# A change to a kernel

A Trainium2 kernel in raw Bass. Each change is traced through the code before it is run; then its result is given, and at the end why.

## The inputs

From the reference program:

~~~python
D_MODEL = 2048
BATCH = 1
SEQ = 256
DEPTH = 1
CHUNK = 64
EPS = 1e-6
M_HEADS = 4
M_DV = 256
M_DQK = 128
M_WIDTH = M_HEADS * M_DV
M_QK_WIDTH = M_HEADS * M_DQK
C_WIDTH = 1024
C_GROUPS = 8
C_KERNEL = 3
D_FF = 5504
F_KERNEL = 3
SPLIT_SIZES = (M_QK_WIDTH, M_QK_WIDTH, M_WIDTH, M_WIDTH, M_HEADS, M_HEADS,
               C_WIDTH, C_WIDTH, C_WIDTH, D_MODEL, D_MODEL)
IN_WIDTH = sum(SPLIT_SIZES)
F_GATE_OFFSET = 2 * M_QK_WIDTH + 2 * M_WIDTH + M_HEADS
N_META = 16
POOL_WIDTH = D_MODEL
POOL_WINDOWS = (2, 4, 8, 16)
POOL_GROUPS = len(POOL_WINDOWS)
POOL_GROUP_DIM = POOL_WIDTH // POOL_GROUPS
LRU_WIDTH = D_MODEL
LRU_HEAD_DIM = 256
LRU_HEADS = LRU_WIDTH // LRU_HEAD_DIM
CONV_WIDTH = 4
LRU_C = 8.0
D_FF_2 = 4 * D_MODEL
NORM_EPS = 1e-6
IN_SPLITS = (POOL_WIDTH,
             POOL_WIDTH + LRU_WIDTH,
             POOL_WIDTH + 2 * LRU_WIDTH,
             POOL_WIDTH + 2 * LRU_WIDTH + D_MODEL)
IN_COLS = POOL_WIDTH + 2 * LRU_WIDTH + 2 * D_MODEL
def setup_inputs(seed=0):
    out = dict(first_inputs(seed))
    for name, value in second_inputs(seed + 1).items():
        if name != "x":
            out[name + "_2"] = value
    return out
def setup_inputs(seed=0):
    import zlib
    import numpy as np
    out = dict(_drawn_inputs(seed))
    spreads = {}
    factors = {'mlstm_head_g': 8.0,
     'norm_ffn_g': 3.693,
     'ffn_conv_b': 3.738,
     'norm1_g_2': 5.058,
     'pool_scale_2': 18.8,
     'conv_b_2': 12.913,
     'gate_a_b_2': 200.0,
     'gate_x_b_2': 200.0,
     'norm2_g_2': 14.487,
     'final_g_2': 22.031}
    for name, (base, spread) in spreads.items():
        noise = np.random.default_rng([zlib.crc32(name.encode()), seed]).standard_normal(out[name].shape)
        drawn = base * np.exp(spread * noise) if base else spread * noise
        out[name] = __import__('jax').numpy.asarray(drawn.astype(out[name].dtype))
    for name, factor in factors.items():
        out[name] = (out[name] * factor).astype(out[name].dtype)
    return out
~~~

## The kernel

This version passes the check below. Parts that the changes do not touch are left out, as marked.

~~~python
import concourse.bass as bass
from concourse import mybir
from contextlib import ExitStack
F32 = mybir.dt.float32
F32R = mybir.dt.float32r
ALU = mybir.AluOpType
ACT = mybir.ActivationFunctionType
AX = mybir.AxisListType
ds = bass.ds
P = 128
D = 2048
T = 256
NT = D // P
META = 16
MAIN = 64
TM = META + T
GW = 4
# ... lines 18 to 26 stand in the diff
FF2_TILES = 64
LRU_TILES = NT
EPS = 1e-6
NEG = -1e30
class Phase:
    def __init__(self, name, groups, chunks, unroll=False):
        self.name, self.groups, self.chunks, self.unroll = name, groups, chunks, unroll
        self.bodies = groups // 2
        self.first, self.s, self.index = 0, 0, 0
MIXED = ("mix_p0", "mix_p1", "gates_0", "pool_gate_0", "mix_p2", "pool_gate_1", "gates_1", "pool_gate_2", "mix_p3",
         "pool_gate_3", "gates_2", "gelu_0", "gelu_1", "gates_3", "gelu_2", "gelu_3")
def plan():
    names = [
        ("qkvo", 6, 4), ("conv_in", 6, 4), ("mix_gate", 8, 4),
        ("branch_m", 4, 2), ("branch_c", 4, 2), ("out1", 4, 4),
        ("up_0", 8, 4), ("down_0", 4, 4), ("up_1", 8, 4), ("down_1", 4, 4),
        ("up_2", 4, 4), ("up_3", 2, 4), ("down_2", 4, 3),
        ("pool_in", 4, 4), ("lru_in", 4, 4),
    ]
    names += [(name, 0 if name.startswith("gates") else 1, 1 if name[:5] in ("gates", "mix_p") else 4)
              for name in MIXED]
    names += [("lru_gate", 4, 4), ("out2", 4, 4)]
    for q in range(4):
        names += [(f"mlp1_{q}", 4, 4), (f"mlp2_{q}", 4, 4)]
    unrolled = ("down_2", "lru_in", "pool_in", "up_3")
    phases, g, c = {}, 0, 0
    for name, groups, chunks in names:
        ph = Phase(name, groups, chunks, name in unrolled)
        ph.g0, ph.c0 = g, c
        g += groups
        if name in MIXED:
            ph.index = int(name[-1])
            ph.s = ph.g0 % 2 if groups else 0
            ph.g0 -= ph.s
            ph.c0 -= ph.s * chunks
            ph.first = 2 * ph.c0
# ... lines 63 to 69 stand in the diff
    [("norm_mix_g", 16), ("b_in_a", 24), ("b_in_b", 56), ("mlstm_head_g", 8), ("norm_ffn_g", 16)],
    [("ffn_conv_b", 86), ("conv_w", 24), ("norm_out_g", 16)],
    [("ffn_w0", 86), ("norm1_g_2", 16), ("pool_scale_2", 16)],
    [("ffn_w1", 86), ("conv_b_2", 16), ("norm2_g_2", 16)],
    [("ffn_w2", 86), ("lru_lambda_2", 16), ("final_g_2", 16)],
    [("conv_w_2", 64), ("gate_a_b_2", 16), ("gate_x_b_2", 16)],
]
COLUMN = {}
for _s, _rows in enumerate(STAGES):
    _at = 0
    for _name, _n in _rows:
        COLUMN[_name] = (_s * P + _at, _n)
        _at += _n
def build(nc, a, out):
    PH, GROUPS, CHUNKS = plan()
    ctx = ExitStack()
    with ctx:
        def sb(name, shape, dt=F32, stack=ctx):
            return stack.enter_context(nc.sbuf_tensor(name, shape, dt))
        sems = {}
        def sem(name):
# ... lines 91 to 98 stand in the diff
        hn = sb("hn", [P, NT, MAIN + 2 * T], F32R)
        with ExitStack() as early:
            heads = sb("heads", [P, 2 * NT, T], F32, early)
        act = sb("act", [P, NT, 2 * T], F32R)
        meta_lo = hn[:, :, MAIN - 2 * META:MAIN - META]
        cols = sb("cols", [P, len(STAGES) * P])
        ident = sb("ident", [P, P])
        ones = sb("ones", [P, P])
        eps = sb("eps", [P, 1])
        tiny = sb("tiny", [P, 1])
        scale = sb("scale", [P, TM])
        gain2 = sb("gain2", [P, NT])
        rms_out = sb("rms_out", [P, 2])
        sp8 = sb("sp8", [P, NT])
        work = sb("work", [P, 8752])
        with ExitStack() as early:
            lo2 = sb("lo2", [P, NT, TM], F32R, early)
        misc = sb("misc", [P, NT * TM])
        psum = ctx.enter_context(nc.psum_tensor("psum", [P, 8, 512], F32))
        def view(t, at, *shape):
            n = 1
            for s in shape:
                n *= s
            v = t[:, at:at + n]
            if len(shape) == 2:
                v = v.rearrange("p (a b) -> p a b", b=shape[1])
# ... lines 125 to 137 left out
        def over_tiles(row, n=GW):
            return row.unsqueeze(1).to_broadcast([P, n, row.shape[1]])
# ... lines 140 to 157 left out
        pool_v = view(work, 0, NT, TM)
        xc = view(work, 4400, NT, TM)
        out_nat = view(work, 0, 2, D)
        act_flat = act[:, :, :].rearrange("p a b -> p (a b)")
        xc_parts = [view(act_flat, 16 + j * GW * 2 * TM, GW, 2 * TM) for j in range(2)]
        lru_pad = [view(heads_flat, at, GW, TM + 3) for at in (0, 2192)]
        pool_sums = [view(heads_flat, 1100, GW, TM), xc[:, 12:16, :]]
        gy, gs = view(heads_flat, 4368, GW, T), view(heads_flat, 5392, GW, T)
        pool_row = (12, 8, 12, 12)
        AUX = (2, 3, 6, 7)
        rows3 = sb("rows3", [HEADS, 3, T])
        row_a, row_b, row_c = [rows3[:, j, :] for j in range(3)]
        logits = misc[0:2 * HEADS, 4096:4352]
        decay = view(misc, 0, HEADS, T + P)
        scores = view(misc, 1536, HEADS, T + P)
        num_sq = [view(misc, 3072 + 512 * j, 2, T) for j in range(2)]
        ccol = sb("ccol", [P, 2, HEADS])
        gate_b = sb("gate_b", [2 * HEADS, 1])
        z_q, i_q, a_q, w_q = [view(misc, j * GW * TM, GW, TM) for j in range(4)]
# ... lines 177 to 188 stand in the diff
            return w.rearrange("(k p) n -> p k n", p=P)
        W_in, W_in2 = by_tiles(a["w_in"]), by_tiles(a["w_in_2"][0])
        W_bm, W_bc = by_tiles(a["w_branch_m"]), by_tiles(a["w_branch_c"])
        W_o, W_o2 = by_tiles(a["w_out"]), by_tiles(a["w_out_2"][0])
        W_up, W_down = by_tiles(a["w_up"]), by_tiles(a["w_down"])
        W_m1, W_m2 = by_tiles(a["mlp_w1_2"][0]), by_tiles(a["mlp_w2_2"][0])
        W_pool = [by_tiles(a["pool_w_2"][0, g]) for g in range(4)]
        W_ga = a["gate_a_w_2"][0].rearrange("h (k p) n -> p (h k) n", p=P)
        W_gx = a["gate_x_w_2"][0].rearrange("h (k p) n -> p (h k) n", p=P)
        SOURCE = {
            "qkvo": (W_in, 0, 0), "conv_in": (W_in, 0, 3080), "mix_gate": (W_in, 0, 6152),
            "branch_m": (W_bm, 0, 0), "branch_c": (W_bc, 0, 0), "out1": (W_o, 0, 0),
            "down_0": (W_down, 0, 0), "down_1": (W_down, 16, 0), "down_2": (W_down, 32, 0),
            "lru_in": (W_in2, 0, D), "pool_in": (W_in2, 0, 0),
            "lru_gate": (W_in2, 0, 4 * D), "out2": (W_o2, 0, 0),
        }
        for q in range(4):
            SOURCE[f"mix_p{q}"] = (W_pool[q], 0, -q * NC)
            SOURCE[f"gelu_{q}"] = (W_in2, 0, 2 * D)
# ... lines 208 to 210 left out
        UP_FIRST = {"up_0": 0, "up_1": 16, "up_2": 32, "up_3": 40}
        def rows(src, r):
            return src.rearrange("(r p) -> r p", p=P)[0:r, :]
        COLUMN_ROWS = {
            "norm_mix_g": a["norm_mix_g"], "b_in_a": a["b_in"][0:GATE_COL], "b_in_b": a["b_in"][GATE_COL + 8:],
            "mlstm_head_g": a["mlstm_head_g"], "norm_ffn_g": a["norm_ffn_g"], "ffn_conv_b": a["ffn_conv_b"],
            "norm_out_g": a["norm_out_g"], "ffn_w0": a["ffn_conv_w"][0], "ffn_w1": a["ffn_conv_w"][1],
            "ffn_w2": a["ffn_conv_w"][2], "norm1_g_2": a["norm1_g_2"][0], "pool_scale_2": a["pool_scale_2"][0],
            "conv_b_2": a["conv_b_2"][0], "norm2_g_2": a["norm2_g_2"][0], "lru_lambda_2": a["lru_lambda_2"][0],
            "final_g_2": a["final_g_2"],
            "conv_w": a["conv_w"].rearrange("k (r p) -> (k r) p", p=P),
            "conv_w_2": a["conv_w_2"][0].rearrange("k (r p) -> (k r) p", p=P),
            "gate_a_b_2": a["gate_a_b_2"][0].rearrange("h (r p) -> (h r) p", p=P),
            "gate_x_b_2": a["gate_x_b_2"][0].rearrange("h (r p) -> (h r) p", p=P),
        }
        def load_stage(eng, s, done):
            at = 0
            for name, n in STAGES[s]:
                src = COLUMN_ROWS[name]
                if len(src.shape) == 1:
                    src = rows(src, n)
                eng.dma_start(stage[at:at + n, s, :], src).then_inc(sem(done), 16)
                at += n
# ... lines 234 to 247 stand in the diff
            return 2 * ph.c0 + HB(ph) * i + loc if isinstance(i, int) else loc
        def nothing(j, ph, i, s):
            pass
        def follow(left, j):
            step, ph, i, s = left
            step(j, ph, i, s)
        def packed(s, tiles=GW):
            return psum[:, 4 * s:4 * s + 2, :].rearrange("p b (c t) -> p (b c) t", t=T)[:, 0:tiles, :]
        def stream(eng, ph, split, step, left, first=None, final=None, each=None):
            n = HB(ph) // 2
            end = ph.bodies - 1
            def body(i, left, first, at_end):
                for s in range(2):
                    for k in range(n):
                        if isinstance(i, int) and 2 * ph.c0 + 2 * n * i + s * n + k == 0:
                            pass
                        elif not isinstance(i, int) or not last_of_all(ph, i, AHEAD + s * n + k):
                            split(ph, i, AHEAD + s * n + k)
                        if first:
                            first(s * n + k)
# ... lines 268 to 274 left out
            left = body(0, left, first, end == 0)
# ... lines 276 to 284 left out
        def stream_one(ph, split, step, left, hook=None):
            n = HB(ph) // 2
            for k in range(n):
                split(ph, 0, AHEAD + ph.s * n + k)
                if hook:
                    hook(k)
                for j in (k + 1,) if k < n - 1 else range(n, STEPS):
                    follow(left, j)
            left = (step, ph, 0, ph.s)
            follow(left, 0)
            return left
        def finish(left):
            for j in range(1, STEPS):
                follow(left, j)
            return (nothing, None, 0, 0)
        STAGE_DMAS = sum(len(r) for r in STAGES[1:])
        STEPS = 8
        MIDDLE = 3
        NORM_SQUARES = {0: 4, 1: 8, 2: 16, 3: 20, 4: 24}
        @block.sync
        def _(sp):
            def load_x(q):
                sp.dma_start(x_nat[:, :, q * 512:(q + 1) * 512],
# ... lines 308 to 318 stand in the diff
                if ph.name.startswith("up"):
                    tiles = 3 if ph.name == "up_3" else GW
                    first = UP_FIRST[ph.name] * P + s * FF_TILES * P
                    w, k0, c_first = W_up, 0, first
                    column, n = c_first + i * NC, tiles * P
                else:
                    w, k0, c_first = SOURCE[ph.name]
                    column, n = c_first + ((2 * i + s) if ph.name not in MIXED else ph.index) * NC, NC
                for j in range(nch):
                    if ph.name == "qkvo" and body == 0 and s == 0:
                        load_x(j)
                    kt = min(CK, w.shape[1] - k0 - CK * j)
                    cl = s * nch + j
                    load(ph.c0 + per_body * i + cl, ph.first // 2 + cl + (body * per_body if ph.unroll else 0), NC,
# ... lines 333 to 343 stand in the diff
                    for i in range(ph.bodies):
                        for s in range(2):
                            load_group(ph, i, i, s)
                            if ph.name == "qkvo" and i == 0 and s == 0:
                                for later in range(1, len(STAGES)):
                                    load_stage(sp, later, "stage_loaded")
                else:
                    with sp.Fori(0, ph.bodies) as i:
                        for s in range(2):
                            load_group(ph, 0, i, s)
            for t in range(2):
                for half in range(2):
                    c = slice(half * D // 2, (half + 1) * D // 2)
                    for e in ("even", "odd"):
                        sp.wait_ge(sem(f"out_copied_{e}"), 2 * t + half + 1)
                    sp.dma_start(out[0, t * P:(t + 1) * P, c], out_nat[:, t, c]).then_inc(sem("out_stored"), 16)
            sp.wait_ge(sem("out_stored"), 64)
        @block.gpsimd
        def _(pool):
# ... lines 363 to 377 left out
        def _(pe):
            mm = nc.tensor.matmul
            pe.sem_inc(half_used, 1)
# ... lines 381 to 393 left out
            def turn_stage(s, bank, at):
                nr = sum(n for _, n in STAGES[s])
# ... lines 396 to 401 left out
            def norm_total(n, rows=1):
                pe.wait_ge(sem("squares_summed"), NORM_SQUARES[n])
                for src in range(rows):
                    for q in range(4):
                        last = mm(psum[:, 6, src * T:(src + 1) * T], ones[:, 0:P], (part, part2)[src][:, q, :],
                                  start=(q == 0), stop=(q == 3))
                last.then_inc(sem("norm_total"), 1)
            def group(ph, i, s, body, rhs, kts, tiles=GW, waits=(), middle=None, each=None):
# ... lines 410 to 412 left out
                for k in range(nh):
                    if k % 2 == 0 and k // 2 < len(waits):
                        pe.wait_ge(*waits[k // 2])
                    hl = ph.first + s * nh + k + (body * 2 * nh)
                    pe.wait_ge(lo_ready, 2 * ph.c0 + (2 * nh) * i + s * nh + k + 1)
                    hi = whi[:, hl % SLOTS, :].rearrange("p (k n) -> p k n", n=NC)
                    lo = wlo[:, hl % SLOTS, :].rearrange("p (k n) -> p k n", n=NC)
                    for kk in range(2):
                        kt = 2 * k + kk
                        if kt >= kts:
                            continue
                        both = rhs(kt)
                        first, end = kt == 0, kt == kts - 1
                        for m in range(tiles):
# ... lines 427 to 431 left out
                            else:
                                mm(o, hi[:, kk, w], both[:, 0, :], start=first and m % 2 == 0, stop=False)
# ... lines 434 to 436 left out
                    last.then_inc(half_used, 1)
# ... lines 438 to 441 left out
            def group_wide(ph, i, s, body, waits=(), middle=None):
# ... lines 443 to 445 left out
                for k in range(nh):
# ... lines 447 to 449 left out
                    pe.wait_ge(lo_ready, 2 * ph.c0 + (2 * nh) * i + s * nh + k + 1)
                    hi = whi[:, hl % SLOTS, :].rearrange("p (k n) -> p k n", n=NC)
                    lo = wlo[:, hl % SLOTS, :].rearrange("p (k n) -> p k n", n=NC)
                    for kk in range(2):
                        kt = 2 * k + kk
                        for m in range(GW):
                            o = psum[:, 4 * s + m, 0:TM]
                            w = slice(m * P, (m + 1) * P)
                            mm(o, hi[:, kk, w], hn[:, kt, MAIN - META:MAIN + T], start=(kt == 0), stop=False)
                            mm(o, hi[:, kk, w], lo2[:, kt, :], start=False, stop=False)
                            last = mm(o, lo[:, kk, w], hn[:, kt, MAIN - META:MAIN + T], start=False, stop=(kt == NT - 1))
                    last.then_inc(half_used, 1)
                    if middle and k == MIDDLE:
                        middle()
            def run(name, rhs, kts=NT, tiles=(GW, GW), waits=(), middle=None, freed=None, each=None):
                ph = PH[name]
                def body(i, number, first):
                    for s in range(2):
                        if first and s == 1 and freed:
                            pe.wait_ge(*freed)
                        m = middle if first and s == 0 else None
                        w = waits if first and s == 0 else ()
# ... lines 472 to 487 left out
            def from_hn(kt):
                return hn[:, kt, MAIN:MAIN + 2 * T].rearrange("p (a t) -> p a t", t=T)
# ... lines 490 to 498 left out
            def gate_logits():
                pe.wait_ge(sem("gates_scaled"), 1)
                pe.wait_ge(sem("x_copied"), 8)
                for kt in range(NT):
                    last = mm(psum[0:8, 3, 0:T], wif[:, kt, :], h[:, kt, :], start=(kt == 0), stop=(kt == NT - 1))
# ... lines 504 to 611 left out
            from_act = lambda kt: act[:, kt, :].rearrange("p (a t) -> p a t", t=T)
            run("branch_m", from_act, kts=8, waits=[(sem("hm_split"), 1), (sem("hm_split"), 2)])
            run("branch_c", lambda kt: from_act(8 + kt), kts=8, waits=[(sem("conv_split"), 1), (sem("conv_split"), 2)])
# ... lines 615 to 620 left out
            run("up_3", from_hn, tiles=(3, 3))
            run("down_2", from_act, kts=11, waits=[(sem("ff_split"), 1 + q + 9) for q in range(3)])
# ... lines 623 to 625 left out
            def gates(q):
                ph = PH[f"gates_{q}"]
                pe.wait_ge(psum_freed, PH["lru_in"].g0 + 4 + 2)
                pe.wait_ge(sem("xc_split"), q + 1)
                xq = xc_parts[q % 2]
                for s in range(2):
                    H = 2 * ph.c0 + s
                    pe.wait_ge(lo_ready, H + 1)
                    hi = whi[:, H % SLOTS, :].rearrange("p (h k n) -> p h k n", h=2, k=2)
                    lo = wlo[:, H % SLOTS, :].rearrange("p (h k n) -> p h k n", h=2, k=2)
                    for m in range(GW):
# ... lines 637 to 640 left out
                        for k in range(2):
                            kt = 2 * (m // 2) + k
                            mm(o, hi[:, m // 2, k, w], xq[:, kt, 0:TM], start=(k == 0), stop=False)
                            mm(o, hi[:, m // 2, k, w], xq[:, kt, TM:2 * TM], start=False, stop=False)
                            last = mm(o, lo[:, m // 2, k, w], xq[:, kt, 0:TM], start=False, stop=(k == 1))
                        last.then_inc(half_used if m == GW - 1 else sem("gate_made"), 1)
            def one(name):
                ph = PH[name]
                group(ph, 0, ph.s, 0, from_hn, NT)
            def mix(g4):
                ph = PH[f"mix_p{g4}"]
                group(ph, 0, ph.s, 0, lambda kt: from_act(pool_row[g4] + kt), 4, waits=[(sem("pool_split"), g4 + 1)])
# ... lines 653 to 683 left out
                            last = mm(psum[:, 7, t:t + 1], part[:, j, t * P:(t + 1) * P], ones[:, 0:1],
                                      start=(j == 0), stop=(j == 3))
                    last.then_inc(sem("norm_total"), 1)
                for t in range(2):
                    if q == 3 and t == 1:
                        pe.wait_ge(sem("norm_root"), 6)
                    for f in range(4):
                        last = nc.tensor.transpose(psum[:, 4 * t + q, f * P:(f + 1) * P],
                                                   h[:, 4 * q + f, t * P:(t + 1) * P], ident[:, :])
                    last.then_inc(sem("out_turned"), 1)
        @block.scalar
        def _(ac):
            A = nc.scalar.activation
            load_stage(ac, 0, "first_stage_loaded")
            ac.dma_start(meta_nat, a["meta_tokens_2"]).then_inc(sem("meta_loaded"), 16)
            ac.dma_start(wif, by_tiles(a["w_in"])[:, :, GATE_COL:GATE_COL + 8]).then_inc(sem("gates_loaded"), 16)
            ac.dma_start(gate_b[:, :], a["b_in"][GATE_COL:GATE_COL + 8].rearrange("(r o) -> r o", o=1))\
                .then_inc(sem("gate_b_loaded"), 16)
# ... lines 702 to 711 stand in the diff
            def run(name, step, left, first=None, final=None, each=None):
                return stream(ac, PH[name], split, step, left, first, final, each)
            def root(n):
                ac.wait_ge(sem("norm_total"), n + 1)
                A(stream_scale, psum[:, 6, 0:T], ACT.Sqrt, bias=eps[:, 0:1], scale=1.0 / D).then_inc(sem("norm_root"), 1)
            def at_norm(n):
                return lambda x: root(n) if x == MIDDLE + 1 else None
            def high(g, gain):
                for m in range(GW):
                    last = A(hn[:, ds(GW * g + m, 1), MAIN:MAIN + T], h[:, ds(GW * g + m, 1), :], ACT.Copy,
                             scale=gain(GW * g + m))
                last.then_inc(sem("operand_hi"), 1)
            def square(count, g, gain=None):
                ac.wait_ge(sem("squares_summed"), count)
                if gain is None:
                    A(squares, h[:, ds(GW * g, GW), :], ACT.Square).then_inc(sem("squared"), 1)
                else:
                    for m in range(GW):
                        last = A(squares2[:, m:m + 1, :], h[:, ds(GW * g + m, 1), :], ACT.Square, scale=gain(GW * g + m))
                    last.then_inc(sem("squared"), 1)
            def token_squares(q):
                ac.wait_ge(sem(f"x_loaded_{q}"), 16)
                if q:
                    ac.wait_ge(sem("token_sum"), 2 * q)
                for t in range(2):
                    A(view(work, 6160 + 512 * t, 1, 512).rearrange("p a b -> p (a b)"),
                      x_nat[:, t, q * 512:(q + 1) * 512], ACT.Square,
                      accum_out=token_sums[:, t, q:q + 1]).then_inc(sem("token_sum"), 1)
            def meta_root():
                ac.wait_ge(sem("meta_loaded"), 16)
                ac.wait_ge(sem("ones_ready"), 4)
                A(meta_sq, meta_nat, ACT.Square, accum_out=meta_ss[:, 0:1]).then_inc(sem("meta_squared"), 1)
                ac.wait_ge(sem("meta_squared"), 1)
                A(meta_ss[:, 1:2], meta_ss[:, 0:1], ACT.Sqrt, bias=eps[0:META, 0:1], scale=1.0 / D)\
                    .then_inc(sem("meta_root"), 1)
            for q in range(4):
                token_squares(q)
                if q == 0:
# ... lines 750 to 756 stand in the diff
                def step(j, ph, i, s):
                    if j == 1:
                        scaled(ph, i, s)
                        for m in range(GW):
                            f = GW * (2 * i + s) + m
                            t = tiles[:, ds(f, 1), :]
                            last = A(t, t, func(i), bias=dcol(name[0], name[1] + f))
                        last.then_inc(sem(done), 1)
                return step
            left = (nothing, None, 0, 0)
            def head_bias(j, ph, i, s):
                if j == 1:
                    scaled(ph, i, s)
                    for m in range(GW):
                        t = qkvo[2 * i + s][:, m, :]
                        last = A(t, t, ACT.Sigmoid if i == 2 else ACT.Identity, bias=col("b_in_a", GW * (2 * i + s) + m))
                    last.then_inc(sem("biased"), 1)
            def heads_steps(x):
# ... lines 775 to 780 left out
                elif x == 12:
                    ac.wait_ge(sem("cols_copied"), 1)
                    c0, n0 = COLUMN["lru_lambda_2"]
                    A(lam[0], cols[:, c0:c0 + n0], ACT.Abs).then_inc(sem("lam_abs"), 1)
# ... lines 785 to 814 left out
            def hm_high(x):
                if x == 3:
                    for q in range(2):
                        ac.wait_ge(sem("hm_made"), q + 1)
                        A(act[:, 4 * q:4 * q + 4, 0:T], hm[:, 4 * q:4 * q + 4, :], ACT.Copy).then_inc(sem("hm_hi"), 1)
# ... lines 820 to 822 left out
            def conv_steps(j, ph, i, s):
                into_conv(j, ph, i, s)
                if j in (3, 4):
                    q = j - 3
                    ac.wait_ge(sem("conv_prod"), q + 1)
                    for m in range(GW):
                        f = 4 * q + m
                        last = A(conv_in[:, 8 + f, :], conv_pad[:, f, 2:2 + T], ACT.Copy, scale=col("conv_w", 16 + f))
                    last.then_inc(sem("conv_tap"), 1)
                elif j in (5, 6):
                    q = j - 5
                    ac.wait_ge(sem("conv_made"), q + 1)
                    A(act[:, 8 + 4 * q:12 + 4 * q, 0:T], conv_in[:, 8 + 4 * q:12 + 4 * q, :], ACT.Copy)\
                        .then_inc(sem("conv_hi"), 1)
            left = run("conv_in", into_conv, left, first=hm_high, final=conv_steps)
            left = run("mix_gate", add_bias(mix_gate, ("b_in_b", 24), "mix_gate_ready", lambda i: ACT.Sigmoid), left)
            left = run("branch_m", nothing, left)
            def merged_high(j, ph, i, s):
                if j == 1:
                    for q in (s,) if i == 0 else (2, 3) if s == 1 else ():
                        ac.wait_ge(sem("merged"), 1 + q + 1)
                        A(act[:, 4 * q:4 * q + 4, 0:T], mix_gate[:, 4 * q:4 * q + 4, :], ACT.Copy)\
# ... lines 845 to 860 left out
            def up(first, base, tiles=GW):
                def step(j, ph, i, s):
                    b = base + i
                    if j == 1:
                        scaled(ph, i, s)
                        for m in range(tiles):
                            t = s * FF_TILES + first + GW * i + m
# ... lines 868 to 873 left out
                    elif j == 4 and s == 1:
                        ac.wait_ge(sem("ff_made"), b + 1)
                        A(act[:, ds(first % 16 + GW * i, tiles), 0:T], made[:, 0:tiles, :], ACT.Copy)\
                            .then_inc(sem("ff_hi"), 1)
                return step
            left = run("up_0", up(0, 0), left, first=at_norm(1))
# ... lines 880 to 883 left out
            left = run("up_3", up(40, 10, 3), left)
            left = run("down_2", residual(8, lambda t: gain2[:, ds(t, 1)], lambda t: dcol("norm_out_g", t)), left)
# ... lines 886 to 892 left out
            def lru_tap(g):
                ac.wait_ge(psum_freed, PH["lru_in"].g0 + g + 3)
# ... lines 895 to 905 left out
            def pool_high(g):
                ac.wait_ge(sem("pool_diff"), g + 1)
                if g >= 2:
                    done = PH[f"mix_p{0 if g == 2 else 2}"]
                    ac.wait_ge(psum_freed, done.g0 + done.s + 3)
                r = pool_row[g]
                A(act[:, r:r + 4, 0:T], pool_v[:, 4 * g:4 * g + 4, META:TM], ACT.Copy).then_inc(sem("pool_hi"), 1)
            def xc_high(q):
                ac.wait_ge(sem("xc_made"), (12, 16, 16, 16)[q])
                ac.wait_ge(sem("pool_diff"), 4)
                if q == 1:
                    done = PH["mix_p1"]
                    ac.wait_ge(psum_freed, done.g0 + done.s + 3)
                elif q >= 2:
                    ac.wait_ge(half_used, 1 + 2 * PH[f"gates_{q - 2}"].c0 + 2)
                A(xc_parts[q % 2][:, :, 0:TM], xc[:, 4 * q:4 * q + 4, :], ACT.Copy).then_inc(sem("xc_hi"), 1)
            def pool_steps(x):
                if x in (6, 15):
                    pool_high((6, 15).index(x))
            left = run("pool_in", nothing, left, first=both_roots)
            left = run("lru_in", lru_conv, left, each=pool_steps)
            def gate_sigmoids(q, s):
                ph = PH[f"gates_{q}"]
                dst, bias = ((z_q, "gate_a_b_2"), (i_q, "gate_x_b_2"))[s]
                if q:
                    ac.wait_ge(sem("lru_scanned"), q)
                for m in range(GW):
                    if m < GW - 1:
                        ac.wait_ge(sem("gate_made"), 6 * q + 3 * s + m + 1)
                    else:
                        ac.wait_ge(half_used, 1 + 2 * ph.c0 + s + 1)
                    A(dst[:, m, :], psum[:, AUX[m], 0:TM], ACT.Sigmoid, bias=col(bias, 4 * q + m))\
                        .then_inc(sem("gate_sigmoid"), 1)
            def one(name, step, left, hook=None):
                return stream_one(PH[name], split, step, left, hook)
            def gates(q, left):
# ... lines 942 to 959 left out
                return one(f"gates_{q}", step, left, hook)
# ... lines 961 to 1009 left out
            def lru_gate(j, ph, i, s):
# ... lines 1011 to 1014 left out
                if j == 3:
                    ac.wait_ge(sem("merged2"), g + 1)
                    A(act[:, ds(GW * g, GW), 0:T], pool_v[:, ds(GW * g, GW), META:TM], ACT.Copy)\
# ... lines 1018 to 1020 left out
            def mlp(base):
                def step(j, ph, i, s):
                    g = 2 * i + s
                    if j == 1:
                        ac.wait_ge(sem("mlp_made"), base + g + 1)
                        A(act[:, ds(GW * g, GW), 0:T], made, ACT.Copy).then_inc(sem("mlp_hi"), 1)
                return step
            for q in range(4):
                left = run(f"mlp1_{q}", mlp(4 * q), left, first=at_norm(3) if q == 0 else None)
# ... lines 1030 to 1032 left out
            A(rms_out[:, :], psum[:, 7, 0:2], ACT.Sqrt, bias=eps[:, 0:1], scale=1.0 / D).then_inc(sem("norm_root"), 1)
            ac.wait_ge(sem("rms_ready"), 1)
            for t in range(2):
                for q in (0, 2):
                    ac.wait_ge(sem("out_turned"), 2 * q + t + 1)
                    A(out_nat[:, t, q * 512:(q + 1) * 512], psum[:, 4 * t + q, :], ACT.Copy, scale=rms_out[:, t:t + 1])\
                        .then_inc(sem("out_copied_even"), 1)
        @block.vector
        def _(ve):
            V = nc.vector
            for name in STARTS_AT_ONE:
                ve.sem_inc(sem(name), 1)
            for name in STARTS_AT_FOUR:
                ve.sem_inc(sem(name), 4)
            chain = [0]
            def link(ins):
                chain[0] += 1
                ins.then_inc(sem("vector_chain"), 1)
                ve.wait_ge(sem("vector_chain"), chain[0])
# ... lines 1052 to 1059 stand in the diff
            def scaled_total(ph, i, s, dst, tiles=GW, unused=None):
                if unused is not None:
                    ve.wait_ge(*unused)
                ve.wait_ge(sem("scale_ready"), ph.scale)
                V.tensor_tensor(dst, summed(ph, i, s, tiles), over_tiles(stream_scale, tiles), ALU.mult)\
                    .then_inc(psum_freed, 1)
            def totalled(ph, i, s):
                ve.wait_ge(psum_freed, ph.g0 + 2 * i + s + 3)
            def run(name, step, left, first=None, final=None, each=None):
                return stream(ve, PH[name], split, step, left, first, final, each)
            def low_of(dst, src, high, done):
                V.tensor_tensor(dst, src, high.bitcast(F32), ALU.subtract).then_inc(done, 1)
            def sum_squares(count, g, src, dst):
                ve.wait_ge(sem("squared"), count + 1)
                V.tensor_reduce(dst[:, ds(g, 1), :].rearrange("p o t -> p (o t)"), src.rearrange("p k t -> p t k"),
                                AX.X, ALU.add).then_inc(sem("squares_summed"), 1)
            def low_operand(n, g, gain, wide=False):
                ve.wait_ge(sem("operand_hi"), 4 * n + g + 1)
                for again in range(2 if wide else 1):
                    for m in range(GW):
                        t = GW * g + m
                        dst = lo2[:, ds(t, 1), META:TM] if again else hn[:, ds(t, 1), MAIN + T:MAIN + 2 * T]
                        last = V.scalar_tensor_tensor(dst, h[:, ds(t, 1), :], gain(t),
                                                      hn[:, ds(t, 1), MAIN:MAIN + T].bitcast(F32),
                                                      ALU.mult, ALU.subtract)
                    last.then_inc(sem("lo2_made" if again else "operand_split"), 1)
            def scale_from_root(count):
                ve.wait_ge(sem("norm_root"), count)
                V.reciprocal(stream_scale, stream_scale).then_inc(sem("scale_ready"), 1)
            def copy_x(q):
                for b in range(2):
                    ve.wait_ge(sem("x_turned"), 2 * q + b + 1)
                    V.tensor_copy(h[:, 4 * q + 2 * b:4 * q + 2 * b + 2, :],
                                  psum[:, (2, 6)[q % 2] + b, :].rearrange("p (f t) -> p f t", t=T))\
                        .then_inc(sem("x_copied"), 1)
            ve.sem_inc(psum_freed, 1)
            for q in range(4):
                copy_x(q)
                if q == 0:
                    ve.wait_ge(sem("first_cols_turned"), 1)
                    nr = sum(n for _, n in STAGES[0])
                    V.tensor_copy(cols[:, 0:nr], psum[:, 4, 0:nr]).then_inc(sem("first_cols_copied"), 1)
                    ve.wait_ge(sem("first_cols_copied"), 1)
# ... lines 1103 to 1109 stand in the diff
            V.tensor_reduce(token_total, token_sums, AX.X, ALU.add).then_inc(sem("token_total"), 1)
            ve.wait_ge(sem("gates_loaded"), 16)
            g0 = COLUMN["norm_mix_g"][0]
            V.tensor_tensor(wif, wif, cols[:, g0:g0 + NT].unsqueeze(2).to_broadcast([P, NT, 8]), ALU.mult)\
                .then_inc(sem("gates_scaled"), 1)
            def first_root():
                ve.wait_ge(sem("meta_root"), 1)
                link(V.reciprocal(meta_ss[:, 1:2], meta_ss[:, 1:2]))
                V.tensor_scalar(meta_nat, meta_nat, meta_ss[:, 1:2], None, ALU.mult).then_inc(sem("meta_normed"), 1)
            def make_logits():
                ve.wait_ge(sem("gate_b_loaded"), 16)
                ve.wait_ge(sem("if_made"), 1)
                ve.wait_ge(sem("scale_ready"), 1)
                link(V.tensor_tensor(logits, psum[0:8, 3, 0:T], stream_scale[0:8, :], ALU.mult))
                V.tensor_scalar(logits, logits, gate_b[:, 0:1], None, ALU.add).then_inc(sem("logits_made"), 1)
            def copy_rest():
                ve.wait_ge(sem("cols_turned"), 1)
                for s in range(1, len(STAGES)):
                    nr = sum(n for _, n in STAGES[s])
# ... lines 1129 to 1140 left out
                link(V.tensor_tensor(meta_lo, meta_f, hn[:, :, MAIN - META:MAIN].bitcast(F32), ALU.subtract))
# ... lines 1142 to 1166 left out
            def heads_steps(x):
# ... lines 1168 to 1182 left out
                elif x == 12:
                    ve.wait_ge(sem("f_step"), 3)
                    link(V.tensor_tensor(row_b, row_b, row_a, ALU.subtract))
                    link(V.tensor_tensor_scan(row_a, ones[0:HEADS, 0:1].to_broadcast([HEADS, T]), row_b, 0.0,
                                              ALU.mult, ALU.add))
                    link(V.tensor_tensor(row_c, logits[0:HEADS, :], row_a, ALU.subtract))
# ... lines 1189 to 1206 left out
                elif x in (28, 36):
                    j = (28, 36).index(x)
# ... lines 1209 to 1275 left out
            left = run("conv_in", into_conv, left, first=hm_steps, final=conv_steps)
# ... lines 1277 to 1324 left out
            def up(first, base, tiles=GW):
                def step(j, ph, i, s):
# ... lines 1327 to 1329 left out
                    elif j == 2:
                        ve.wait_ge(sem("ff_tap"), 2 * b + s + 1)
                        for k in (1, 0):
                            for m in range(tiles):
                                t = s * FF_TILES + first + GW * i + m
# ... lines 1335 to 1350 left out
                    elif j == 5 and s == 1:
                        ve.wait_ge(sem("ff_hi"), b + 1)
                        dst = act[:, ds(first % 16 + GW * i, tiles), :]
                        low_of(dst[:, :, T:2 * T], made[:, 0:tiles, :], dst[:, :, 0:T], sem("ff_split"))
                return step
            left = run("up_0", up(0, 0), left, first=lambda x: scale_from_root(2) if x == MIDDLE + 1 else None)
# ... lines 1357 to 1360 left out
            left = run("up_3", up(40, 10, 3), left)
            left = run("down_2", residual(8, 2, lambda t: gain2[:, ds(t, 1)], double=True), left)
# ... lines 1363 to 1378 left out
            def copy_wide(dst, unused=None):
                def step(j, ph, i, s):
                    if j == 0:
                        if unused:
                            ve.wait_ge(*unused)
                        ve.wait_ge(half_used, 1 + 2 * ph.c0 + HB(ph) * i + (s + 1) * (HB(ph) // 2))
                        ve.wait_ge(sem("scale_ready"), ph.scale)
                        V.tensor_tensor(dst(2 * i + s), psum[:, 4 * s:4 * s + 4, 0:TM], over_tiles(scale[:, :]), ALU.mult)\
# ... lines 1387 to 1408 left out
            def pool_sum(g, level):
                v = pool_v[:, 4 * g:4 * g + 4, :]
                w = 2 ** level
                src = pool_sums[(level - 1) % 2] if level else v
                if level <= g:
                    dst = pool_sums[level % 2]
                    link(V.tensor_tensor(dst[:, :, 2 * w - 1:TM], src[:, :, 2 * w - 1:TM], src[:, :, w - 1:TM - w],
                                         ALU.add))
                if level == g:
                    V.scalar_tensor_tensor(v[:, :, META:TM], dst[:, :, META:TM], 1.0 / (2 * w), v[:, :, META:TM],
                                           ALU.mult, ALU.subtract).then_inc(sem("pool_diff"), 1)
# ... lines 1420 to 1424 left out
            def pool_steps(x):
                g = x // 8
                if x == 0:
                    totalled(PH["pool_in"], 1, 1)
# ... lines 1429 to 1437 left out
            left = run("pool_in", copy_wide(lambda g: pool_v[:, ds(GW * g, GW), :]), left, first=clear_pads)
            left = run("lru_in", lru_conv, left, each=pool_steps)
            def one(name, step, left, hook=None):
                return stream_one(PH[name], split, step, left, hook)
            def gates(q, left, hook=None):
# ... lines 1443 to 1462 left out
                return one(f"gates_{q}", step, left, hook)
# ... lines 1464 to 1472 left out
            def pool_gate(g, left, hook=None):
                def step(j, ph, i, s):
                    if j == 0:
                        scaled_total(ph, i, s, gy)
                    elif j == 2:
                        totalled(PH[f"mix_p{g}"], 0, PH[f"mix_p{g}"].s)
# ... lines 1479 to 1537 left out
            def lru_gate(j, ph, i, s):
# ... lines 1539 to 1548 left out
                elif j == 4:
                    ve.wait_ge(sem("merged2_hi"), g + 1)
                    dst = act[:, ds(GW * g, GW), :]
                    low_of(dst[:, :, T:2 * T], pool_v[:, ds(GW * g, GW), META:TM], dst[:, :, 0:T], sem("merged2_split"))
            left = run("lru_gate", lru_gate, left)
            left = run("out2", residual(16, 3, lambda t: dcol("norm2_g_2", t)), left)
            def mlp(base):
                def step(j, ph, i, s):
# ... lines 1557 to 1562 left out
                    elif j == 2:
                        ve.wait_ge(sem("mlp_hi"), base + g + 1)
                        dst = act[:, ds(GW * g, GW), :]
                        low_of(dst[:, :, T:2 * T], made, dst[:, :, 0:T], sem("mlp_split"))
                return step
            for q in range(4):
                left = run(f"mlp1_{q}", mlp(4 * q), left,
                           first=(lambda x: scale_from_root(5) if x == MIDDLE + 1 else None) if q == 0 else None)
# ... lines 1571 to 1585 left out
def kernel(**inputs):
# ... lines 1587 to 1591 left out
    for name in _INS:
        array = np.ascontiguousarray(inputs[name])
        arrays[f"in_{name}"] = array
        args[name] = nc.dram_tensor(f"in_{name}", array.shape, mybir.dt.from_np(array.dtype),
# ... lines 1596 to 1600 left out
~~~

## The check

Each version is built for the chip and then run in the instruction-level simulator with its race detector on. The run must end, and the outputs must be finite and agree with the reference within bounds. A version can fail by a data race, a semaphore race, a deadlock, NaN or inf, wrong values, a read of memory that it has not written, or a refusal by the build. The simulator fills memory that was never written with NaN and refuses most reads of bytes that still belong to an earlier tile. The race detector takes semaphore waits and drains, with what follows from them, as order. Queue order serves between TensorE's matmuls and transposes, except in the row-tile case below; on another engine it does not order a compute instruction's write after an earlier compute instruction's read, whatever the distance. It also counts as data races, when nothing orders them, two engines on one PSUM bank and 32-partition quadrant, reads included; two matmuls from different row tiles of one tiling mode into one bank and quadrant; and two Pool instructions in which different Q7 cores both read or both write the same 16 partitions, the cores being counted from each operand's start partition. A wait on an engine's compute instruction covers its earlier compute instructions. Most reads of SBUF or PSUM bytes last written under another tensor's name are refused, padding included.

## Change 1, to the kernel above

~~~diff
--- before.py
+++ after.py
@@ -18,9 +18,8 @@
 CK = 4
 NC = GW * P
 HALF = CK // 2 * NC
-RAW = 4
-SLOTS = 4
-AHEAD = 3
+SLOTS = 8
+AHEAD = 5
 HEADS, DQK, DV = 4, 128, 256
 GATE_COL = 3072
 FF_TILES = 43
@@ -63,7 +62,7 @@
             c += chunks
         else:
             c += int(groups * chunks)
-            assert g % 2 == 0 and c % RAW == 0
+            assert g % 2 == 0 and 2 * c % SLOTS == 0
         phases[name] = ph
     return phases, g, c
 STAGES = [
@@ -91,8 +90,9 @@
             if name not in sems:
                 sems[name] = ctx.enter_context(nc.semaphore(name))
             return sems[name]
-        raw = sb("raw", [P, RAW, CK * NC])
         whi = sb("whi", [P, SLOTS, HALF], F32R)
+        with ExitStack() as early:
+            raw = sb("raw", [P, SLOTS, HALF], F32, early)
         wlo = sb("wlo", [P, SLOTS, HALF], F32R)
         h = sb("h", [P, NT, T])
         sb("gap_a", [P, 48])
@@ -177,12 +177,11 @@
         lam = [view(work, 8592 + NT * j, 1, NT).rearrange("p a b -> p (a b)") for j in range(4)]
         mask = work[:, 8336:8336 + T]
         onecol = sb("onecol", [P, HEADS, HEADS])
-        chunk_loaded = [sem(f"chunk_loaded_{r}") for r in range(RAW)]
+        half_loaded = [sem(f"half_loaded_{r}") for r in range(SLOTS)]
         hi_ready, lo_ready, half_used = sem("hi_ready"), sem("lo_ready"), sem("half_used")
         psum_freed = sem("psum_freed")
         STARTS_AT_FOUR = ("squared", "squares_summed")
         STARTS_AT_ONE = ("merged", "lru_out", "ff_split", "mlp_split")
-        GATE_CHUNKS = [PH[f"gates_{q}"].c0 for q in range(4)]
         for ph in PH.values():
             ph.scale = 1 + (ph.g0 >= PH["up_0"].g0) + (ph.g0 >= PH["pool_in"].g0) + (ph.g0 >= PH["mlp1_0"].g0)
         def by_tiles(w):
@@ -234,14 +233,21 @@
         block = ctx.enter_context(nc.Block())
         def HB(ph):
             return int(4 * ph.chunks)
-        def gates_loaded_by(c):
-            return sum(1 for gate in GATE_CHUNKS if gate <= c and gate % RAW == c % RAW)
-        def chunk_value(ph, i, loc):
+        def loaded_value(ph, i, loc):
             if isinstance(i, int):
-                c = (2 * ph.c0 + HB(ph) * i + loc) // 2
-                return 16 * (c // RAW + 1) + 16 * gates_loaded_by(c)
-            first = ph.c0 // RAW + (HB(ph) // 2 // RAW) * i
-            return 16 * (first + loc // 2 // RAW + 1) + 16 * gates_loaded_by(ph.c0 + loc // 2 % RAW)
+                return 16 * ((2 * ph.c0 + HB(ph) * i + loc) // SLOTS + 1)
+            return 16 * (2 * ph.c0 // SLOTS + HB(ph) // SLOTS * i + loc // SLOTS + 1)
+        PARTIAL = {}
+        for half in range(2 * PH["up_3"].c0, 2 * PH["up_3"].c0 + 16):
+            PARTIAL[half] = (2, 3 * P)
+        for g in range(4):
+            PARTIAL[2 * PH["down_2"].c0 + 6 * g + 5] = (1, NC)
+        def filled(t, ph, i, loc):
+            half = 2 * ph.c0 + HB(ph) * i + loc if isinstance(i, int) else -1
+            if half not in PARTIAL:
+                return t
+            kt, n = PARTIAL[half]
+            return t.rearrange("p (k n) -> p k n", n=NC)[:, 0:kt, 0:n]
         def last_of_all(ph, i, loc):
             return 2 * ph.c0 + HB(ph) * i + loc >= 2 * CHUNKS
         def half_number(ph, i, loc):
@@ -308,11 +314,14 @@
                              a["x"][0].rearrange("(t p) n -> p t n", p=P)[:, :, q * 512:(q + 1) * 512])\
                     .then_inc(sem(f"x_loaded_{q}"), 16)
             def load(c, c_slot, dst_cols, src):
-                if not (isinstance(c, int) and c < RAW):
-                    sp.wait_ge(lo_ready, 2 * c - 2 * RAW + 2)
-                kt, n = src.shape[1], src.shape[2]
-                dst = raw[:, c_slot % RAW, :].rearrange("p (k n) -> p k n", n=dst_cols)[:, 0:kt, 0:n]
-                sp.dma_start(dst, src).then_inc(chunk_loaded[c_slot % RAW], 16)
+                for e in range(2):
+                    rows_here = src[:, 2 * e:min(2 * e + 2, src.shape[1]), :]
+                    kt, n = rows_here.shape[1], rows_here.shape[2]
+                    slot = (2 * c_slot + e) % SLOTS
+                    if not (isinstance(c, int) and 2 * c + e < SLOTS):
+                        sp.wait_ge(half_used, 1 + 2 * c + e - SLOTS + 1)
+                    dst = raw[:, slot, :].rearrange("p (k n) -> p k n", n=dst_cols)[:, 0:kt, 0:n]
+                    sp.dma_start(dst, rows_here).then_inc(half_loaded[slot], 16)
             def load_group(ph, body, i, s):
                 nch = ph.chunks
                 per_body = 2 * nch
@@ -333,11 +342,12 @@
                          w[:, k0 + CK * j:k0 + CK * j + kt, ds(column, n)])
             for ph in PH.values():
                 if ph.name.startswith("gates"):
-                    sp.wait_ge(lo_ready, 2 * ph.c0 - 2 * RAW + 2)
-                    r, q = ph.c0 % RAW, ph.index
+                    q = ph.index
                     for s, w in enumerate((W_ga, W_gx)):
-                        sp.dma_start(raw[:, r, s * HALF:(s + 1) * HALF].rearrange("p (k n) -> p k n", n=256),
-                                     w[:, 4 * q:4 * q + 4, :]).then_inc(chunk_loaded[r], 16)
+                        sp.wait_ge(half_used, 1 + 2 * ph.c0 + s - SLOTS + 1)
+                        slot = (2 * ph.c0 + s) % SLOTS
+                        sp.dma_start(raw[:, slot, :].rearrange("p (k n) -> p k n", n=256),
+                                     w[:, 4 * q:4 * q + 4, :]).then_inc(half_loaded[slot], 16)
                 elif ph.name in MIXED:
                     load_group(ph, 0, 0, ph.s)
                 elif ph.unroll or ph.name == "qkvo":
@@ -702,10 +712,10 @@
             def split(ph, i, loc):
                 hc = 2 * ph.c0 + HB(ph) * i + loc
                 n = half_number(ph, i, loc)
-                ac.wait_ge(chunk_loaded[n // 2 % RAW], chunk_value(ph, i, loc))
+                ac.wait_ge(half_loaded[n % SLOTS], loaded_value(ph, i, loc))
                 if not (isinstance(hc, int) and hc < SLOTS):
                     ac.wait_ge(half_used, 1 + hc - SLOTS + 1)
-                A(whi[:, n % SLOTS, :], raw[:, n // 2 % RAW, n % 2 * HALF:(n % 2 + 1) * HALF], ACT.Copy)\
+                A(filled(whi[:, n % SLOTS, :], ph, i, loc), filled(raw[:, n % SLOTS, :], ph, i, loc), ACT.Copy)\
                     .then_inc(hi_ready, 1)
             def scaled(ph, i, s):
                 ac.wait_ge(psum_freed, ph.g0 + 2 * i + s + 3)
@@ -750,7 +760,7 @@
                     ac.wait_ge(sem("first_cols_copied"), 1)
                 ac.wait_ge(sem("x_copied"), 2 * q + 2)
                 high(q, lambda t: col("norm_mix_g", t))
-                if q < 2:
+                if q < 3:
                     split(PH["qkvo"], 0, 2 * q)
                     split(PH["qkvo"], 0, 2 * q + 1)
             def add_bias(tiles, name, done, func):
@@ -1052,8 +1062,8 @@
             def split(ph, i, loc):
                 n = half_number(ph, i, loc)
                 ve.wait_ge(hi_ready, 2 * ph.c0 + HB(ph) * i + loc + 1)
-                V.tensor_tensor(wlo[:, n % SLOTS, :], raw[:, n // 2 % RAW, n % 2 * HALF:(n % 2 + 1) * HALF],
-                                whi[:, n % SLOTS, :].bitcast(F32), ALU.subtract).then_inc(lo_ready, 1)
+                V.tensor_tensor(filled(wlo[:, n % SLOTS, :], ph, i, loc), filled(raw[:, n % SLOTS, :], ph, i, loc),
+                                filled(whi[:, n % SLOTS, :].bitcast(F32), ph, i, loc), ALU.subtract).then_inc(lo_ready, 1)
             def summed(ph, i, s, tiles=GW):
                 ve.wait_ge(half_used, 1 + 2 * ph.c0 + HB(ph) * i + (s + 1) * (HB(ph) // 2))
                 return packed(s, tiles)
@@ -1103,7 +1113,7 @@
                     ve.sem_inc(psum_freed, 1)
                     ve.wait_ge(sem("x_copied"), 2)
                 low_operand(0, q, lambda t: col("norm_mix_g", t))
-                if q < 2:
+                if q < 3:
                     split(PH["qkvo"], 0, 2 * q)
                     split(PH["qkvo"], 0, 2 * q + 1)
             ve.wait_ge(sem("token_sum"), 8)
~~~

### Trace

1. Hunks in order.
 - Constants: RAW=4 goes, SLOTS 4→8, AHEAD 3→5.
 - `plan` assert: `2 * c % SLOTS == 0`.
 - Allocation: `raw` becomes [P,8,HALF] in an `ExitStack` that closes before `wlo`; `whi` and `wlo` double.
 - Semaphores: four `chunk_loaded` become eight `half_loaded`; `GATE_CHUNKS` goes.
 - Helpers: `loaded_value`, `PARTIAL`, `filled`.
 - Sync `load`: one DMA per half, waiting on `half_used` instead of `lo_ready`; the gates load likewise.
 - Scalar `split`: new wait and `filled` operands. Start-up splits: `q < 3`.
 - Vector `split`: `filled` operands. Start-up splits: `q < 3`.

2. Space. Before: raw 4·2048·4 = 32 KiB, whi 16 KiB, wlo 16 KiB, total 64 KiB. After: whi 8·1024·4 = 32 KiB, raw 32 KiB released, wlo 32 KiB at the same address. Total 64 KiB, so `h` and the rest do not move. `wlo` slot n lies exactly on `raw` slot n.

3. Is the overlay safe within a slot? For half H, scalar reads raw and increments `hi_ready`. Vector waits `hi_ready` ≥ H+1, then reads raw and whi and writes wlo element by element on the same bytes. It is a two-input fp32 operation with identical addresses, so no element is overwritten before its own read. Scalar's raw read is ordered ahead of the write by `hi_ready`.

4. Slot reuse. `half_used` starts at 1, so half H' done gives H'+2. The load of H waits for `1 + H - 8 + 1` = H-6, which is H' = H-8 done. H=8 waits for 2: half 0 used. H=100 waits for 94: half 92 used. TensorE reached that point only after `lo_ready`, which followed `hi_ready`, so the DMA follows every reader of raw, whi and wlo in that slot. Halves 0 to 7 load with no wait, into untouched slots.

5. Do slots agree on all engines? Sync uses `(2 * c_slot + e) % SLOTS`, the splits `n % SLOTS`, TensorE `hl % SLOTS`. Chunk totals are 24, 24, 32, 8, 8, 16, 32, 16, 32, 16, 16, 8, 12, 16, 16, then the mixed run 4+4+16+16 = 40, then 16s. Each is a multiple of 4, so the assert holds and each ordinary phase starts at slot 0. With a loop register, HB is 16 or 8, a multiple of 8, so using only `loc` is right.

6. down_2 has HB = 12, not a multiple of 8. Body 1 starts four slots on. Sync passes body=i because the phase is unrolled: c_slot 6 gives slot 12%8 = 4. With two bodies, an integer i gives n = 2·c0+12, slot 4. TensorE adds `(body * 2 * nh)` = 12, slot 4, if `body` is 1. The call that passes it is in lines 472 to 487, left out; the printed formula gives the right slot for the body number. Mixed phases use `ph.first = 2 * ph.c0`, absolute, and `gates` uses H = 2·c0+s. These agree.

7. Semaphore values. `half_loaded[slot]` gets one 16 per half. H=0 waits 16, H=8 waits 32, H=23 waits 48 = 16·(23//8+1). The loop form is 16·(2c0//8 + HB//8·i + loc//8 + 1), the same number. Gates halves are now one DMA each, so no correction term is needed. Can two DMAs share one semaphore in flight? The second waits until TensorE used the first's half, after scalar met the full value. The in-flight warning in the Trainium skill's DMA page is respected.

8. Partly loaded halves. up_3 loads 2 tiles of 384 columns: `PARTIAL` (2, 3·P) over 16 halves, and 2 groups × 4 chunks × 2 = 16. down_2's last chunk has 11-8 = 3 tiles, so e=0 carries two and e=1 one; `PARTIAL` marks 6g+5 with (1, NC), for g 0 to 3. `filled` keys on the absolute half, so splits issued from up_2 or from up_3 five ahead are covered. up_2 has two bodies; whether both run with integer i depends on lines 276 to 284, left out, but `left = body(0,...)` and the `end` body suggest integers. TensorE reads m<3 in up_3 and skips kt 11 in down_2. No read meets a stale name. Gates fill 4·256 = 1024 = HALF.

9. Start-up. Splits 0 to 5 are issued at q = 0, 1, 2; stream position 0 would split half 5 and is passed; position 1 splits half 6. None missing, none doubled. Sync issues halves 0 to 7 without waiting, then the stage loads, then the s=1 group. At the end `last_of_all` stops the integer bodies.

10. Deadlock? At position p, scalar and vector formerly needed TensorE past half p-1 (p+3-4); now p-3 (p+5-8). The sync wait for p+5 is the same p-3. At `MIDDLE` TensorE has used start+3; the split at k=4 needs start+1. TensorE needs `lo_ready` from vector position p-5 instead of p-3. Every circular requirement got looser, so no cycle forms here.

11. Looser waits may uncover a race. Vector's step 0 waits for the group's last half e; `lo_ready` for e now comes from position e-5, two earlier, so it covers fewer of the preceding vector reads. Does step 0 overwrite a buffer read in late steps? `made` in the mlp and up phases has `mlp_split` and `ff_split` starting at one, and branches have `merged`, which fit explicit reuse waits. Scalar steps that call `scaled` follow `psum_freed`, which covers all earlier vector work. `gy` between pool gates has a mix or gates phase in between, so the split at k=2 of the next gate already follows all of its reads. `hi_ready` is waited for at the same program position as before, so scalar reads stay covered.

12. The gelu and residual steps (1479 to 1537 and other places) are left out. gelu_0 followed by gelu_1 is the case where a read of a scratch at step 3 or 4 would lose its cover; the printed `lru_out` starting value suggests an explicit wait. Printed lines show no fault.

13. Reuse of `act`: `pool_high` and `xc_high` have explicit `psum_freed` or `half_used` waits, including xc part 1 (flat 2192 to 4368) against row 8, which waits for mix_p1. The mlp and lru_gate copies follow completion of their own group. The final readout has explicit waits.

14. Weighing. Slots, counts, partial extents and start-up all agree. The riskiest new access is the DMA into `raw` over `wlo` bytes that TensorE reads; `sp.wait_ge(half_used, 1 + 2 * c + e - SLOTS + 1)` closes it. What remains is an implicit order lost in lines left out, which would be a data race. The forecast is a pass.

Verdict before the run: it passes the check (chance of passing: 70 in 100).

### Result

The version passed the check. It also gave the right result on a Trainium2 chip.

## Why change 1 passed

A near version read memory that it had not written, or went out of bounds:

~~~text
RuntimeError: Attempt to read data for sbuf tensor raw (id: 7) accessed memory that's potentially conflicting with
  - wlo (line 87, 
~~~

From that version to this one:

~~~diff
--- before.py
+++ after.py
@@ -238,4 +238,15 @@
                 return 16 * ((2 * ph.c0 + HB(ph) * i + loc) // SLOTS + 1)
             return 16 * (2 * ph.c0 // SLOTS + HB(ph) // SLOTS * i + loc // SLOTS + 1)
+        PARTIAL = {}
+        for half in range(2 * PH["up_3"].c0, 2 * PH["up_3"].c0 + 16):
+            PARTIAL[half] = (2, 3 * P)
+        for g in range(4):
+            PARTIAL[2 * PH["down_2"].c0 + 6 * g + 5] = (1, NC)
+        def filled(t, ph, i, loc):
+            half = 2 * ph.c0 + HB(ph) * i + loc if isinstance(i, int) else -1
+            if half not in PARTIAL:
+                return t
+            kt, n = PARTIAL[half]
+            return t.rearrange("p (k n) -> p k n", n=NC)[:, 0:kt, 0:n]
         def last_of_all(ph, i, loc):
             return 2 * ph.c0 + HB(ph) * i + loc >= 2 * CHUNKS
@@ -705,5 +716,5 @@
                 if not (isinstance(hc, int) and hc < SLOTS):
                     ac.wait_ge(half_used, 1 + hc - SLOTS + 1)
-                A(whi[:, n % SLOTS, :], raw[:, n % SLOTS, :], ACT.Copy)\
+                A(filled(whi[:, n % SLOTS, :], ph, i, loc), filled(raw[:, n % SLOTS, :], ph, i, loc), ACT.Copy)\
                     .then_inc(hi_ready, 1)
             def scaled(ph, i, s):
@@ -1052,6 +1063,6 @@
                 n = half_number(ph, i, loc)
                 ve.wait_ge(hi_ready, 2 * ph.c0 + HB(ph) * i + loc + 1)
-                V.tensor_tensor(wlo[:, n % SLOTS, :], raw[:, n % SLOTS, :],
-                                whi[:, n % SLOTS, :].bitcast(F32), ALU.subtract).then_inc(lo_ready, 1)
+                V.tensor_tensor(filled(wlo[:, n % SLOTS, :], ph, i, loc), filled(raw[:, n % SLOTS, :], ph, i, loc),
+                                filled(whi[:, n % SLOTS, :].bitcast(F32), ph, i, loc), ALU.subtract).then_inc(lo_ready, 1)
             def summed(ph, i, s, tiles=GW):
                 ve.wait_ge(half_used, 1 + 2 * ph.c0 + HB(ph) * i + (s + 1) * (HB(ph) // 2))
~~~

The riskiest spot is the overlay. `raw` is allocated in an `ExitStack` that closes before `wlo`, so both names own the same 32 KiB per partition, slot on slot. Under the check's rule, most reads of bytes last written under another tensor's name are refused, so each read of `raw` by the two splits must stay within what its own DMA just wrote.

Full halves satisfy this, and two kinds do not. In up_3, `load` writes 2 × 384 of 2 × 512 elements. The last half of each down_2 group holds one row tile, 512 of 1024, because 11 tiles leave 3 for the third chunk. The rest of such a slot still holds `wlo` values from its earlier use. The near version read `raw[:, n % SLOTS, :]` whole and was refused, with `raw` named as conflicting with `wlo`. The half is not named; likely it was the first of up_3. `PARTIAL` and `filled` cut both splits to the loaded extent. TensorE uses three column tiles in up_3 and skips kt 11 in down_2, so it needs nothing more.

Reuse of a slot is ordered by `sp.wait_ge(half_used, 1 + 2 * c + e - SLOTS + 1)`: the half eight earlier has been multiplied, hence split, before the DMA writes. The vector write of `wlo` over `raw` follows scalar's read through `hi_ready`.

The trace in hindsight. The forecast was right. Steps 3, 4 and 8 decided it: overlay order, slot reuse and partial extents. Step 10's "Every circular requirement got looser" is false. The load of chunk c formerly waited for `lo_ready` 2c-6, that is half 2c-7 split, which needed half 2c-11 used; now its second half needs half 2c-7 used, which is tighter. The scalar and vector requirement did loosen, from p-1 to p-3, so the absence of a cycle stands. Steps 6, 8, 11 and 12 rested partly on left-out lines: the `body` argument, integer bodies in up_2, and buffer reuse in steps not printed. Step 11 inferred waits from starting values alone. The pass settles these for the simulator, and the chip gave the right result.

To carry over. When two names are laid over the same bytes, compare every read's extent with what the latest write under that name filled, above all for partly loaded slots; then check the wait that orders each reuse.
